# A change to a kernel

A Trainium2 kernel in Tile. Each change is traced through the code before it is run; then its result is given, and at the end why.

## The inputs

From the reference program:

~~~python
D_MODEL = 2048
BATCH = 1
SEQ = 256
DEPTH = 2
HEAD_DIM = 64
RWKV_HEADS = 12
ATTN_HEADS = 12
GMLP_GROUPS = 8
RWKV_WIDTH = RWKV_HEADS * HEAD_DIM
ATTN_WIDTH = ATTN_HEADS * HEAD_DIM
GMLP_WIDTH = GMLP_GROUPS * HEAD_DIM
MIX_WIDTH = RWKV_WIDTH + ATTN_WIDTH + GMLP_WIDTH
DECAY_LORA = 64
AICL_LORA = 64
GATE_LORA = 128
RWKV_COLS = 3 * RWKV_WIDTH + DECAY_LORA + AICL_LORA + GATE_LORA
ATTN_COLS = 3 * ATTN_WIDTH
GMLP_COLS = 2 * GMLP_WIDTH
IN_COLS = RWKV_COLS + ATTN_COLS + GMLP_COLS
DIL_PAIRS = ((128, 1), (512, 4), (2048, 16))
Q_BLOCK = 128
ROPE_THETA = 500000.0
ROT_DIM = HEAD_DIM // 4
GMLP_CHUNK = 128
D_FF = 5632
CONV_WIDTH = 3
NORM_EPS = 1e-6
GN_EPS = 1e-5
RWKV_LN_EPS = 64e-5
DECAY_SCALE = math.exp(-0.5)
NEG_INF = -1e30
kernel_name = "hybrid_rwkv7_dilated_attn_gmlp_trunk"
_drawn_inputs = setup_inputs
def setup_inputs(seed: int = 0) -> dict:
    key = jax.random.key(seed)
    keys = jax.random.split(key, 32)
    counter = [0]
    def nxt():
        kk = keys[counter[0]]
        counter[0] += 1
        return kk
    f32 = jnp.float32
    nrm = lambda shape, scale: scale * jax.random.normal(nxt(), shape, f32)
    gain = lambda shape: 1.0 + nrm(shape, 0.05)
    L, D = DEPTH, D_MODEL
    return {
        "x": jax.random.normal(nxt(), (BATCH, SEQ, D), f32),
        "positions": jnp.broadcast_to(jnp.arange(SEQ, dtype=jnp.int32), (BATCH, SEQ)),
        "norm_mix_pre": gain((L, D)),
        "norm_mix_post": gain((L, D)),
        "norm_ffn_pre": gain((L, D)),
        "norm_ffn_post": gain((L, D)),
        "w_in": nrm((L, D, IN_COLS), D ** -0.5),
        "rwkv_mu": jax.random.uniform(nxt(), (L, RWKV_COLS), f32),
        "rwkv_w0": nrm((L, RWKV_WIDTH), 1.0),
        "rwkv_w2": nrm((L, DECAY_LORA, RWKV_WIDTH), DECAY_LORA ** -0.5),
        "rwkv_a0": nrm((L, RWKV_WIDTH), 0.5),
        "rwkv_a2": nrm((L, AICL_LORA, RWKV_WIDTH), AICL_LORA ** -0.5),
        "rwkv_g2": nrm((L, GATE_LORA, RWKV_WIDTH), GATE_LORA ** -0.5),
        "rwkv_k_k": 0.85 + nrm((L, RWKV_WIDTH), 0.05),
        "rwkv_k_a": gain((L, RWKV_WIDTH)),
        "rwkv_r_k": nrm((L, RWKV_HEADS, HEAD_DIM), 0.1),
        "rwkv_ln_g": gain((L, RWKV_WIDTH)),
        "rwkv_ln_b": nrm((L, RWKV_WIDTH), 0.02),
        "attn_norm_g": gain((L, ATTN_WIDTH)),
        "gmlp_ln_g": gain((L, GMLP_WIDTH)),
        "gmlp_ln_b": nrm((L, GMLP_WIDTH), 0.02),
        "gmlp_ws": nrm((L, GMLP_GROUPS, GMLP_CHUNK, GMLP_CHUNK), GMLP_CHUNK ** -0.5),
        "gmlp_bs": 1.0 + nrm((L, GMLP_GROUPS, GMLP_CHUNK), 0.1),
        "gmlp_norm_g": gain((L, GMLP_WIDTH)),
        "w_out": nrm((L, MIX_WIDTH, D), MIX_WIDTH ** -0.5),
        "ffn_up": nrm((L, D, 2 * D_FF), D ** -0.5),
        "ffn_conv_w": nrm((L, CONV_WIDTH, 2 * D_FF), CONV_WIDTH ** -0.5),
        "ffn_conv_b": nrm((L, 2 * D_FF), 0.02),
        "ffn_down": nrm((L, D_FF, D), D_FF ** -0.5),
    }
def setup_inputs(seed=0):
    import zlib
    import numpy as np
    out = dict(_drawn_inputs(seed))
    spreads = {}
    factors = {'rwkv_k_k': 8.0, 'rwkv_ln_b': 5.201, 'gmlp_ln_g': 3.288, 'gmlp_ln_b': 8.0}
    for name, (base, spread) in spreads.items():
        noise = np.random.default_rng([zlib.crc32(name.encode()), seed]).standard_normal(out[name].shape)
        drawn = base * np.exp(spread * noise) if base else spread * noise
        out[name] = __import__('jax').numpy.asarray(drawn.astype(out[name].dtype))
    for name, factor in factors.items():
        out[name] = (out[name] * factor).astype(out[name].dtype)
    return out
~~~

## The kernel

This version passes the check below. Parts that the changes do not touch are left out, as marked.

~~~python
import math
from contextlib import ExitStack
import numpy as np
import concourse.bass as bass
import concourse.tile as tile
from concourse import mybir
from concourse._compat import with_exitstack
F32 = mybir.dt.float32
F32R = mybir.dt.float32r
F16 = mybir.dt.float16
BF16 = mybir.dt.bfloat16
I32 = mybir.dt.int32
U8 = mybir.dt.uint8
AF = mybir.ActivationFunctionType
ALU = mybir.AluOpType
AX = mybir.AxisListType
P = 128
D = 2048
S = 256
L = 2
HD = 64
RW = 768
AW = 768
GW = 512
NP = 6
RCOLS = 2560
ACOLS = 2304
GCOLS = 1024
DFF = 5632
NU = DFF // P
KT = D // P
GRP = 11
NORM_EPS = 1e-6
GN_EPS = 1e-5
LN_EPS = 64e-5
DECAY = math.exp(-0.5)
THETA = 500000.0
NEG = -1e30
OSHAPE = (128, 2, 2048)
PC = dict(npre=0, nffn=16, mu=32, a0=52, kk=58, ka=64, rk=70, an=76, gn=82, bs=86)
NPC = 94
NCV = 352
PR = dict(lng=0, lnb=768, glng=1536, glnb=2048, nmp=2560, nfp=4608)
NPR = 6656
CS = dict(ident=0, tri=128, lnc=258, ind=642, inv=644)
NCS = 652
LEVELS = [1, 2, 4, 8, 16, 32, 64]
@with_exitstack
def tile_trunk(ctx, tc, x_d, xt_d, pos_d, cst_d, lvl_d, pcol_d, pcv_d, prow_d,
               win_r, win_t, wo1, wo2, wup, wdn, w2_d, a2_d, g2_d, gws_d, out_d):
    nc = tc.nc
    V, A, G, T = nc.vector, nc.scalar, nc.gpsimd, nc.tensor
    PS = bass.MemoryType.PSUM
    NB, RB = 4, 3
    const = ctx.enter_context(tc.tile_pool(name="const", bufs=1))
    wp = ctx.enter_context(tc.tile_pool(name="wp", bufs=NB))
    sm = ctx.enter_context(tc.tile_pool(name="sm", bufs=2))
    pmm = ctx.enter_context(tc.tile_pool(name="pmm", bufs=4, space=PS))
    pmx = ctx.enter_context(tc.tile_pool(name="pmx", bufs=4, space=PS))
    ctx.enter_context(tc.manual_schedule())
    def f(ap):
        return ap.bitcast(F32)
    chunks = []
    steps = []
    live = []
    st = dict(dma=0, hi=0, lo=0, done=0)
    raws, whl, extra = {}, {}, {}
    def emit_dma(upto=1 << 30):
        while st["dma"] < min(len(chunks), st["lo"] + RB, upto):
            w = st["dma"]
            src, n = chunks[w]
            raws[w] = wp.tile([P, 1024], F32, name="raw", bufs=RB)
            nc.sync.dma_start(raws[w][:, :n], src)
            st["dma"] += 1
    def emit_hi():
        w = st["hi"]
        if w == len(chunks):
            return
        if w in extra:
            pair = extra[w]()
            if pair is None:
                return
            hi, lo = pair
        elif sum(v not in extra for v in range(st["done"], w)) < NB:
            hi = wp.tile([P, 1024], F32R, name="whi")
            lo = wp.tile([P, 1024], F32R, name="wlo")
        else:
            return
        emit_dma()
        n = chunks[w][1]
        A.copy(hi[:, :n], raws[w][:, :n])
        whl[w] = (hi, lo)
        st["hi"] += 1
    def emit_lo():
        w = st["lo"]
        if w < st["hi"]:
            n = chunks[w][1]
            hi, lo = whl[w]
            V.tensor_tensor(lo[:, :n], raws.pop(w)[:, :n], f(hi[:, :n]), op=ALU.subtract)
            st["lo"] += 1
            emit_dma()
    def weight(ahead=0):
        while st["lo"] <= st["done"] + ahead:
            emit_hi()
            emit_lo()
        return whl[st["done"] + ahead]
    def mid():
        emit_hi()
        slot()
    def weight_done():
        del whl[st["done"]]
        st["done"] += 1
        emit_lo()
    def spawn(g):
        live.append(g)
    def slot():
        for g in list(live):
            try:
                next(g)
            except StopIteration:
                live.remove(g)
    def boost():
        emit_hi()
        emit_lo()
    def drain():
        while live:
            slot()
    def step(srcs, fn):
        chunks.extend(srcs)
        steps.append(fn)
    x = const.tile([P, 2, D], F32, name="x")
    cst = const.tile([P, NCS], F32, name="cst")
    pcols = [const.tile([P, NPC], F32, name=f"pcol{l}") for l in range(L)]
    nc.scalar.dma_start(pcols[0], pcol_d[0])
    ones = const.tile([P, 1], F32, name="ones")
    V.memset(ones, 1.0)
    A.copy(const.tile([P, 1], F32, name="table"), ones)
    pos_i = const.tile([P, 2], I32, name="pos_i")
    lvl = const.tile([P, 6, P], BF16, name="lvl")
    msk = const.tile([P, 2 * P], U8, name="msk")
# ... lines 141 to 144 left out
    warm = const.tile([P, 256], BF16, name="warm")
    V.memset(warm, 0.0)
    mhalf = const.tile([P, 24], F32, name="mhalf")
    G.memset(mhalf, -0.5)
    ident_h = const.tile([P, P], F16, name="ident_h")
    sin = const.tile([P, 16], F32, name="sin")
    cos = const.tile([P, 16], F32, name="cos")
    def setup(lvl8):
# ... lines 153 to 161 left out
        pos_f = const.tile([P, 2], F32, name="pos_f")
        V.tensor_copy(pos_f, pos_i)
        ang = const.tile([P, 16], F32, name="ang")
# ... lines 165 to 168 left out
        kr = const.tile([P, 16], F32, name="kr")
        magic = 12582912.0
        for period in (2 * math.pi * 4096, 2 * math.pi):
# ... lines 172 to 175 left out
            for bits in (7, 7, 9, 0):
                if bits:
                    q = 2.0 ** (math.floor(math.log2(rest)) + 1 - bits)
                    c = math.floor(rest / q) * q
                else:
                    c = rest
                rest -= c
# ... lines 183 to 187 left out
        A.activation(cos, ang, AF.Sin, scale=0.5)
        yield
        V.tensor_tensor(cos, cos, cos, op=ALU.mult)
        V.tensor_scalar(cos, cos, -2.0, 1.0, op0=ALU.mult, op1=ALU.add)
    def rsqrt(out, ssq, scale, eps):
        n = ssq.shape[-1]
        t = sm.tile([P, 24], F32, name="rs_t")
        V.tensor_scalar(t[:, :n], ssq, scale, eps, op0=ALU.mult, op1=ALU.add)
        G.tensor_tensor(out, t[:, :n], mhalf[:, :n], op=ALU.pow)
    def sumsq(src, acc, n, junk=None):
        if junk is None:
            junk = pmx.tile([P, 512], F32, name="junk", tag="mx")[:, :n]
        A.activation(junk, src, AF.Square, accum_out=acc)
    def t_block(src, gain):
        ps = pmx.tile([P, S], F32, name="ps_t", tag="mx")
        for i in range(2):
            T.transpose(ps[:, i * P:(i + 1) * P], src(i), ident)
        ah = const.tile([P, S], F32R, name="act_hi", bufs=KT)
        al = const.tile([P, S], F32R, name="act_lo", bufs=KT)
        if gain is None:
            A.copy(ah, ps)
            V.tensor_tensor(al, ps, f(ah), op=ALU.subtract)
        else:
            A.activation(ah, ps, AF.Copy, scale=gain)
            V.scalar_tensor_tensor(al, ps, gain, f(ah), op0=ALU.mult, op1=ALU.subtract)
        return ah, al
    def big(n, name):
        return sm.tile([P, 2, ACOLS], F32, name=name, tag="big", bufs=1)[:, :, :n]
    rows_bc = {}
    ready = dict(banks=0)
    def take(n):
        while ready["banks"] + n > 4:
            slot()
        ready["banks"] += n
    def column(o, l):
        return pcols[l][:, o:o + 1]
    def split_hi(act, src, gain):
        ah = const.tile([P, S], F32R, name="act_hi", bufs=KT)
        al = const.tile([P, S], F32R, name="act_lo", bufs=KT)
        A.activation(ah, src, AF.Copy, scale=gain)
        act.append((ah, al))
    def split_lo(act, kt, src, gain):
        ah, al = act[kt]
        V.scalar_tensor_tensor(al, src, gain, f(ah), op0=ALU.mult, op1=ALU.subtract)
    def keep_warm(n):
        ps = pmx.tile([P, 256], F32, name="ps_w0", tag="mx")
        for _ in range(2 * n):
            T.matmul(ps, warm[:, :P], warm, start=True, stop=True)
    def refresh(yg, yl, rs, c, i, on_dve=True, out=False):
        cc = slice(c * 512, (c + 1) * 512)
        y = yg[:, i, cc] if c < 3 else yl[i]
        if on_dve:
            V.scalar_tensor_tensor(x[:, i, cc], y, rs[i], x[:, i, cc], op0=ALU.mult, op1=ALU.add)
        else:
            A.activation(y, y, AF.Copy, scale=rs[i])
            G.tensor_tensor(x[:, i, cc], x[:, i, cc], y, op=ALU.add)
        if out:
            nc.sync.dma_start(out_d[:, i, cc], x[:, i, cc])
    class Wave:
        def __init__(self, tiles, act):
            self.tiles, self.act = tiles, act
            self.base = st["done"]
            self.outs = [t[1]() for t in tiles]
        def part(self, kts, high):
            for kt in kts:
                for e in range(2):
                    hi, lo = weight(self.base + (e if kt < 8 else 2 + e) - st["done"])
                    c = slice(kt % 8 * P, (kt % 8 + 1) * P)
                    ah, al = self.act[kt]
                    if high:
                        T.matmul(self.outs[e], hi[:, c], ah, start=kt == 0, stop=False)
                        T.matmul(self.outs[e], lo[:, c], ah, start=False, stop=False)
                    else:
                        T.matmul(self.outs[e], hi[:, c], al, start=False, stop=kt == 15)
        def done(self):
            for t, ps in zip(self.tiles, self.outs):
                t[2](ps)
    def wave_chunks(tiles, post_in):
        if hasattr(post_in, "room"):
            for q in post_in.rooms:
                extra[len(chunks) + q] = lambda q=q: post_in.room(q)
        chunks.extend((t[0][:, h * 1024:(h + 1) * 1024], 1024) for h in range(2) for t in tiles)
    def rows_of(ss, wait=4):
        tot = ss
        if len(ss.shape) == 3:
            tot = sm.tile([P, 2], F32, name="sst")
            V.tensor_reduce(tot, ss, axis=AX.X, op=ALU.add)
        rstd = sm.tile([P, 2], F32, name="rstd")
        rsqrt(rstd, tot, 1.0 / D, NORM_EPS)
        def row():
            for _ in range(wait):
                yield
            ps = pmx.tile([P, S], F32, name="ps_b1", tag="mx")
            for i in range(2):
                T.transpose(ps[:, i * P:(i + 1) * P], rstd[:, i:i + 1].to_broadcast([P, P]), ident)
            bc = sm.tile([P, S], F32, name="bc", bufs=1)
            A.copy(bc, ps)
            rows_bc["rstd"], rows_bc["bc"] = rstd, bc
        spawn(row())
    def stat(ss, c, junk):
        for i in range(2):
            cc = slice(c * 512, (c + 1) * 512)
            sumsq(x[:, i, cc], ss[:, i, c:c + 1], 512, junk[:, i, cc])
    def opening(gain0, act, tiles):
        xt = sm.tile([P, KT, S], F32, name="xt", tag="big", bufs=1)
        def load(c):
            nc.sync.dma_start(xt[:, 4 * c:4 * c + 4], xt_d[:, 4 * c:4 * c + 4])
# ... lines 295 to 302 left out
        keep_warm(16)
        wave = Wave(tiles, act)
        for c in range(4):
            kts = range(4 * c, 4 * c + 4)
            for kt in kts:
                split_hi(act, xt[:, kt], column(PC[gain0] + kt, 0))
            for kt in kts:
                split_lo(act, kt, xt[:, kt], column(PC[gain0] + kt, 0))
            G.tensor_tensor(q[:, c], q[:, c], q[:, c], op=ALU.mult)
            wave.part(kts, True)
# ... lines 313 to 321 left out
        def stats():
# ... lines 323 to 330 left out
            ss = pmx.tile([P, 2], F32, name="ps_ss", tag="mx")
            for i in range(2):
                T.matmul(ss[:, i:i + 1], q[:, 0, i * P:(i + 1) * P], ones, start=True, stop=True)
            rows_of(ss, 2)
            lvl8 = sm.tile([P, 8 * P], F32, name="lvl8", tag="big", bufs=1)
            nc.gpsimd.dma_start(lvl8, lvl_d)
# ... lines 337 to 339 left out
            for c in range(4):
                for _ in range(12):
                    yield
                nc.scalar.dma_start(x[:, :, c * 512:(c + 1) * 512], x_d[:, :, c * 512:(c + 1) * 512])
        spawn(stats())
        wave.done()
    def boundary(l, gain0, act, post, tiles):
        if post is None:
            return opening(gain0, act, tiles)
        rows_bc.clear()
        yg, yl, rs, (early, stats), close = post
        ss = sm.tile([P, 2, 4], F32, name="ss")
        banks = {}
        def update(c, i, on_dve=True):
            if i or c not in early:
                refresh(yg, yl, rs, c, i, on_dve)
        def tr(g, i):
            if i == 0:
                banks[g] = pmm.tile([P, 2, S], F32, name="ps_t", tag="mm")
            for q in range(2):
                kt = 2 * g + q
                T.transpose(banks[g][:, q, i * P:(i + 1) * P], x[:, i, kt * P:(kt + 1) * P], ident)
        def his(g, g_):
            for kt in range(2 * g, 2 * g_ + 2):
                split_hi(act, banks[kt // 2][:, kt % 2], column(PC[gain0] + kt, l))
        def los(g, g_):
            for kt in range(2 * g, 2 * g_ + 2):
                split_lo(act, kt, banks[kt // 2][:, kt % 2], column(PC[gain0] + kt, l))
        wave = Wave(tiles, act)
        stats[1]()
        keep_warm(10)
        update(0, 0)
        update(2, 0, False)
        update(3, 0, False)
        tr(0, 0)
        tr(1, 0)
        update(0, 1)
        update(2, 1, False)
        tr(0, 1)
        tr(1, 1)
        his(0, 1)
        update(1, 0)
        update(1, 1)
        los(0, 1)
        emit_lo()
# ... lines 385 to 389 left out
        his(2, 3)
        update(3, 1)
        los(2, 3)
        wave.part(range(2, 4), True)
# ... lines 394 to 412 left out
        emit_lo()
        stat(ss, 0, yg)
        wave.part(range(10, 12), True)
        wave.part(range(8, 12), False)
        stat(ss, 1, yg)
        emit_hi()
        wave.part(range(12, 16), True)
        wave.part(range(12, 16), False)
        emit_lo()
        stat(ss, 2, yg)
        stat(ss, 3, yg)
        weight_done()
        emit_hi()
        weight_done()
        rows_of(ss)
        wave.done()
        close()
    def final(post):
        yg, yl, rs, (early, stats), close = post
        stats[1]()
        for c in (1, 2, 3, 0):
            refresh(yg, yl, rs, c, 1, c > 0, True)
        close()
    def ws_step(src, act, out, after):
        def fn():
            ps = out()
            for h in range(2):
                hi, lo = weight()
                for k in range(8):
                    kt = h * 8 + k
                    c = slice(k * P, (k + 1) * P)
                    ah, al = act[kt]
                    T.matmul(ps, hi[:, c], ah, start=kt == 0, stop=False)
                    T.matmul(ps, hi[:, c], al, start=False, stop=False)
                    T.matmul(ps, lo[:, c], ah, start=False, stop=kt == 15)
                    if k == 3:
                        mid()
                weight_done()
                if h == 0:
                    slot()
            after(ps)
            slot()
        step([(src[:, h * 1024:(h + 1) * 1024], 1024) for h in range(2)], fn)
    def as_steps(src, off, act, k0, nk, n, after, tail=0, more=False, late=0, hold=False):
        box = {}
        blocks = [(0, slice(0, n)), (1, slice(0, n))]
        if tail:
            blocks[1:] = [(1, slice(0, n // 2)), (1, slice(n // 2, n))]
        per = 1024 // n
        ds_ = [0] * (nk % per > 0) + list(range(nk % per, nk, per))
        def mm(i, sub, hi, lo, k, kt):
            ah, al = act[k0 + kt]
            ps = box["ps"][i, sub.start]
            c = slice(k * n + sub.start, k * n + sub.stop)
            t = slice(i * P, (i + 1) * P)
            T.matmul(ps, ah[:, t], hi[:, c], start=kt == 0, stop=False)
            T.matmul(ps, ah[:, t], lo[:, c], start=False, stop=False)
            T.matmul(ps, al[:, t], hi[:, c], start=False, stop=kt == nk - 1)
        def alloc():
            take(late)
            box["ps"] = {(i, sub.start): pmm.tile([P, 512], F32, name="ps_as", tag="mm")[:, :sub.stop - sub.start]
                         for i, sub in blocks}
        def chunk(d, m):
            def fn():
                if d == 0:
                    alloc()
                hi, lo = weight()
                for k in range(m):
                    for i, sub in blocks:
                        mm(i, sub, hi, lo, k, d + k)
                    if k == (m - 1) // 2:
                        mid()
                del whl[st["done"]]
                st["done"] += 1
                held = hold and d + m == nk - tail * per
                if d + m == nk:
                    if more and not held:
                        emit_hi()
                    for i, sub in blocks:
                        after(i, box["ps"][i, 0])
                if not held:
                    emit_lo()
                    if more:
# ... lines 496 to 498 left out
        def last():
            group = parts[-tail:]
            if tail == len(parts):
                alloc()
            ws = [weight(q) for q in range(tail)]
            for i, sub in blocks:
                for w, (d, m) in zip(ws, group):
                    for k in range(m):
                        mm(i, sub, *w, k, d + k)
                after(i, box["ps"][i, sub.start], sub)
            for _ in group:
                del whl[st["done"]]
                st["done"] += 1
        parts = [(d, nk % per if n_ == 0 and nk % per else per) for n_, d in enumerate(ds_)]
        res = [([(src[:, off + d * n: off + (d + m) * n], m * n)], chunk(d, m)) for d, m in parts]
        if tail:
            res[-tail:] = [(sum((r[0] for r in res[-tail:]), []), last)]
        return res
    def add(items):
        for srcs, fn in items:
            step(srcs, fn)
    def mixing(l, post_in):
        pcol = pcols[l]
        env = {}
        act, yact = [], []
        es = ExitStack()
        pair_done = [False] * NP
        stage = [0] * NP
        def col(nm, j=0):
            return pcol[:, PC[nm] + j:PC[nm] + j + 1]
        def tmp(nm, shape, bufs=2, dt=F32, tag=None):
            return env["mp"].tile(shape, dt, name=nm, tag=tag or nm, bufs=bufs)
        def rows(t, nm, *ap):
            nc.gpsimd.dma_start(t, bass.AP(tensor=prow_d.tensor, offset=prow_d.offset + l * NPR + nm,
                                           ap=[[0, P], *ap]))
            return t
        def start():
            boundary(l, "npre", act, post_in(), first)
            mp = env["mp"] = es.enter_context(tc.tile_pool(name=f"mp{l}", bufs=1))
            w2 = env["w2"] = mp.tile([P, 1024], F32, name="w2")
            queue = nc.scalar if l == 0 else nc.gpsimd
            queue.dma_start(w2[:65, :RW], w2_d[l])
            a2 = env["a2"] = mp.tile([P, 1024], F32, name="a2")[:, :RW]
            queue.dma_start(a2[64:128], a2_d[l])
            g2 = env["g2"] = mp.tile([P, RW], F32, name="g2")
            queue.dma_start(g2, g2_d[l])
            omm = env["omm"] = mp.tile([P, 20], F32, name="omm")
            G.tensor_scalar(omm, pcol[:, PC["mu"]:PC["mu"] + 20], -1.0, 1.0, op0=ALU.mult, op1=ALU.add)
            hka = env["hka"] = mp.tile([P, 2, NP], F32, name="hka")
            G.tensor_scalar(hka[:, 0], pcol[:, PC["ka"]:PC["ka"] + NP], 0.5, None, op0=ALU.mult)
            G.tensor_scalar(hka[:, 1], pcol[:, PC["ka"]:PC["ka"] + NP], -0.5, 1.0, op0=ALU.mult, op1=ALU.add)
            ha0 = env["ha0"] = mp.tile([P, NP], F32, name="ha0")
            G.tensor_scalar(ha0, pcol[:, PC["a0"]:PC["a0"] + NP], 0.5, None, op0=ALU.mult)
            rki = env["rki"] = mp.tile([P, NP, 2], F32, name="rki")
            G.tensor_tensor(rki, ind[:, None, :].to_broadcast([P, NP, 2]),
                            pcol[:, PC["rk"]:PC["rk"] + NP, None].to_broadcast([P, NP, 2]), op=ALU.mult)
            env["wa"] = mp.tile([P, S], F32, name="wa")
            env["glo"] = mp.tile([P, S], F32, name="glo")
            env["sig"] = mp.tile([P, 2, RW], F32, name="sig")
            env["vt"] = mp.tile([P, 2, RW], F32, name="vt")
            env["bon"] = mp.tile([P, 2, 12], F32, name="bon")
            spl = mp.tile([P, D], F32R, name="spl", tag="rows")
# ... lines 561 to 563 left out
            for nm, nb, shape in (("St", 2, [P, 2, HD]), ("A", 1, [P, 4, P]), ("Aqb", 2, [P, 4, P]),
                                  ("Aak", 2, [P, 4, P]), ("Aqk", 2, [P, 4, P])):
                for b in range(nb):
                    t = mp.tile(shape, F32, name=f"{nm}{b}", tag=nm, bufs=nb)
                    G.memset(t, 0.0)
                    env[nm, b] = t
        def shifted(ps, t, out, done, counted):
            while "bc" not in rows_bc or env.get("shifts", 0) == 2:
                yield
            env["shifts"] = env.get("shifts", 0) + 1
            o = out()
            while o is None:
                yield
                o = out()
            p = tmp("p", [P, S])
            V.tensor_tensor(p, ps, rows_bc["bc"], op=ALU.mult)
            ready["banks"] -= counted
            yield
            A.activation(o, p, AF.Copy, scale=env["omm"][:, t:t + 1])
            yield
            V.scalar_tensor_tensor(o[:, 1:], p[:, :S - 1], col("mu", t), o[:, 1:], op0=ALU.mult, op1=ALU.add)
            env["shifts"] -= 1
            if done is not None:
                yield
                yield from done()
        def rw(t, out, done=None, pool=None):
            def alloc():
                if pool is None:
                    take(1)
                return (pool or pmm).tile([P, 512], F32, name="ps_r", tag="mx" if pool else "mm")[:, :S]
            return (win_r[l, t], alloc,
                    lambda ps: spawn(shifted(ps, t, out, done, pool is None)))
        def rw_tile(t, out, done=None):
            src, alloc, after = rw(t, out, done)
            ws_step(src, act, alloc, after)
        def lora_w():
            for _ in range(4 * l):
                yield
            lora1 = tmp("lora1", [P, S], tag="kk")[:65]
# ... lines 603 to 606 left out
            for i in range(2):
                for h in range(2):
                    ps = pmx.tile([P, 384], F32, name="ps_w", tag="mx")
# ... lines 610 to 615 left out
        def lora_g():
            glo = env["glo"]
            A.activation(glo, glo, AF.Tanh, scale=0.5)
            V.tensor_scalar(glo, glo, 0.5, 0.5, op0=ALU.mult, op1=ALU.add)
            yield
        def bc4(m):
            return m[:, None, :].to_broadcast([P, 4, P])
        def bc2(m):
            return m[:, None, :].to_broadcast([P, 2, P])
        mst, min_ = msk[:, 0:P], msk[:, P:2 * P]
        krv = {}
        def pair(j):
            k, r, v = krv[j]
            sig, vt, Y, wa, a2 = env["sig"], env["vt"], env["sig"], env["wa"], env["a2"]
            jc = slice(j * P, (j + 1) * P)
            while not (env.get("sig_ok") and ready.get("tables")) or (j > 0 and stage[j - 1] < 1):
                yield
            cs = pmx.tile([P, 2, 256], F32, name="ps_c", tag="mx")
            for c in range(2):
                T.matmul(cs[:, c, :129], sig[:, c, jc], tri, start=True, stop=True)
            EL = tmp("EL", [P, 2, 129])
            EN = tmp("EN", [P, 2, 129])
# ... lines 638 to 644 left out
            pa = pmx.tile([P, S], F32, name="ps_a", tag="mx")
            T.matmul(pa, a2[64:128, jc], wa[64:128], start=True, stop=True)
            pn = pmx.tile([P, 2, 2], F32, name="ps_n", tag="mx")
# ... lines 648 to 660 left out
            rb = tmp("rb", [P, 2, 2, HD], 3, tag="t")
            V.tensor_copy(rb, rn.rearrange("p (a b) -> p a b", a=2)[:, :, :, None].to_broadcast([P, 2, 2, HD]))
            yield
            pb = pmx.tile([P, S], F32, name="ps_b", tag="mx")
            for c in range(2):
                T.transpose(pb[:, c * P:(c + 1) * P], rb[:, c].rearrange("p a b -> p (a b)"), ident)
            pv = pmx.tile([P, 2, P], F32, name="ps_v", tag="mx")
            for c in range(2):
                T.transpose(pv[:, c], v[:, c * P:(c + 1) * P], ident)
            V.tensor_tensor(kk, kk, pb, op=ALU.mult)
            A.copy(vt[:, :, jc], pv)
            rk = tmp("rk", [P, S], 3, tag="t")
            G.tensor_tensor(rk, r, kp, op=ALU.mult)
            yield
            AR = tmp("AR", [P, 2, 2, P])
# ... lines 676 to 682 left out
            prk = pmx.tile([P, 2, 2], F32, name="ps_rk", tag="mx")
# ... lines 684 to 690 left out
            ARf = AR.rearrange("p c q t -> p c (q t)")
            while j > 0 and stage[j - 1] < 1.5:
                yield
            def high(src):
                for h in range(2):
                    A.copy(Sp[hs[h], h], src[hs[h]])
            def low(src):
                for h in range(2):
                    V.tensor_tensor(Sp[hs[1 - h], h], src[hs[h]], f(Sp[hs[h], h]), op=ALU.subtract)
            def products(ps):
                for h in range(2):
                    for c in range(2):
                        T.matmul(ps[h][:, c], Sp[:, h, c], Mv[:, h, c], start=True, stop=False)
                        T.matmul(ps[h][:, c], Sp[hs[h], h, c], Lo[hs[h], c], start=False, stop=True)
# ... lines 705 to 721 left out
            ps1 = [pmx.tile([P, 2, 2 * P], F32, name="ps_1", tag="mx") for _ in range(2)]
# ... lines 723 to 732 left out
            X = tmp("X", [P, 4, P], 2, F16)
            M = tmp("M", [P, 4, P], 3, F16, "MQ")
# ... lines 735 to 738 left out
            pk = pmx.tile([P, 2, P], F32, name="ps_k", tag="mx")
# ... lines 740 to 744 left out
            ps3 = [pmx.tile([P, 2, 2 * P], F32, name="ps_3", tag="mx") for _ in range(2)]
# ... lines 746 to 750 left out
            px = pmx.tile([P, 4, P], F32, name="ps_x", tag="mx")
# ... lines 752 to 754 left out
            M = tmp("M", [P, 4, P], 3, F16, "MQ")
# ... lines 756 to 758 left out
            def empty():
                q = tmp("Q", [P, 4, P], 3, F16, "MQ")
                G.memset(q, 0.0)
                return q
            Qn = empty()
            for b in range(1, 6):
                nb = LEVELS[b]
                def half(t, e, u=slice(0, 4)):
                    v = t[:, u].rearrange("p u (n e b) -> p u n e b", e=2, b=nb)[:, :, :, e]
                    return v.rearrange("p u n b -> p (u n) b")
                def unit(ps, u):
                    return ps[:, u:u + 1].rearrange("p u (n b) -> p (u n) b", b=nb)
                def whole(ps):
                    return ps.rearrange("p u (n b) -> p (u n) b", b=nb)
                pq = pmx.tile([P, 4, HD], F32, name="ps_q", tag="mx")
                Q = Qn
# ... lines 775 to 777 left out
                if b < 5:
                    M = tmp("M", [P, 4, P], 3, F16, "MQ")
                    V.tensor_tensor(M, Ah, bc4(lvl[:, b + 1]), op=ALU.mult)
                yield
                pd = pmx.tile([P, 2, 4, HD], F32, name="ps_dx", tag="mx")
# ... lines 783 to 792 left out
            pq = pmx.tile([P, 4, P], F32, name="ps_q", tag="mx")
            for u in range(4):
                T.matmul(pq[dn, u, up], Ah[up, u, dn], X[up, u, up], start=True, stop=True)
            Q = tmp("Q", [P, 4, P], 3, F16, "MQ")
            A.copy(Q[dn, :, up], pq[dn, :, up])
            yield
            pd = pmx.tile([P, 4, P], F32, name="ps_dx", tag="mx")
# ... lines 800 to 805 left out
            px = pmx.tile([P, 4, P], F32, name="ps_x2", tag="mx")
# ... lines 807 to 814 left out
            R = tmp("R", [P, 4, P], 3, F16, "MQ")
# ... lines 816 to 818 left out
            px = pmx.tile([P, 4, P], F32, name="ps_x3", tag="mx")
# ... lines 820 to 822 left out
            for c in range(2):
                vs = [vt[:, c, j * P + h * HD: j * P + (h + 1) * HD] for h in range(2)]
                pr = pmx.tile([P, 2, HD], F32, name="ps_rr", tag="mx")
# ... lines 826 to 828 left out
                if c:
                    ps = pmx.tile([P, 2, 2, HD], F32, name="ps_r2", tag="mx")
# ... lines 831 to 838 left out
                pu = pmx.tile([P, 2, HD], F32, name="ps_u", tag="mx")
                for h in range(2):
                    T.matmul(pu[:, h], Xf[:, 2 * h + c], Rr[:, h], start=True, stop=True)
                U = tmp("U", [P, 2, HD])
                A.mul(U, pu, -1.0)
                yield
                py = pmx.tile([P, 2, HD], F32, name="ps_y", tag="mx")
# ... lines 846 to 848 left out
                if c == 0:
                    pst = pmx.tile([P, 2, HD], F32, name="ps_s", tag="mx")
# ... lines 851 to 864 left out
        def rwkv_post(hf):
# ... lines 866 to 869 left out
            Y4 = Yh.rearrange("p c (h d) -> p c h d", d=HD)
            def bc(ap):
                return ap.rearrange("p (c h) -> p c h", c=2)[:, :, :, None].to_broadcast([P, 2, 6, HD])
            mu = tmp("gmu", [P, 12])
# ... lines 874 to 882 left out
            sqs = [pmx.tile([P, 512], F32, name="gsq", tag="mx")[:, :384] for i in range(2)]
# ... lines 884 to 901 left out
            for i in range(2):
                yield
                ps = pmx.tile([P, 384], F32, name="ps_g", tag="mx")
# ... lines 905 to 929 left out
        def attention():
# ... lines 931 to 937 left out
            def head_pair(j):
                qT = tmp("qT", [P, 2, S], tag="AR")
                pss = [pmx.tile([P, S], F32, name="ps_qt", tag="mx") for _ in range(2)]
# ... lines 941 to 946 left out
                ps = [pmx.tile([P, 3, P], F32, name="ps_sc", tag="mx") for _ in range(2)]
# ... lines 948 to 969 left out
                for h in range(2):
                    pt = pmx.tile([P, 3, P], F32, name="ps_pt", tag="mx")
# ... lines 972 to 977 left out
                po = pmx.tile([P, 2, 2, HD], F32, name="ps_o", tag="mx")
# ... lines 979 to 1015 left out
        def gmlp():
# ... lines 1017 to 1022 left out
            v4 = vv.rearrange("p c (g d) -> p c g d", d=HD)
            def bc(ap):
                return ap.rearrange("p (c h) -> p c h", c=2)[:, :, :, None].to_broadcast([P, 2, 8, HD])
            def rb_(nm):
                o = dict(glng=0, glnb=GW)[nm]
                return prow[:, o:o + GW]
# ... lines 1029 to 1035 left out
            sqs = [pmx.tile([P, 512], F32, name="gsq2", tag="mx") for i in range(2)]
# ... lines 1037 to 1052 left out
            for b in range(2):
                ps = pmx.tile([P, 4, 2, HD], F32, name="ps_gm", tag="mx")
# ... lines 1055 to 1111 left out
        def outk(j, which):
            def out():
                if (j >= 2 and not pair_done[j - 2]) or len(krv.get(j, [])) < which:
                    return None
                krv.setdefault(j, []).append(tmp("krv"[which], [P, S]))
                return krv[j][-1]
            return out
        SP_ = 4
# ... lines 1120 to 1128 left out
        def pre1():
            while not all(pair_done):
                slot()
            while not env.get("post", None) and not (env.get(("post", 0)) and env.get(("post", 1))):
                slot()
            Y = env["sig"]
            for j in range(NP):
                yact.append(t_block(lambda i: Y[:, i, j * P:(j + 1) * P], None))
        def pre1b():
            while not env.get("attn"):
                slot()
            for j in range(NP):
                yact.append(t_block(lambda i: env["o"][j // 2][:, i, j % 2 * P:(j % 2 + 1) * P], col("an", j)))
            env["yacc"] = big(D, "yacc")
        def pre2():
            while not env.get("gmlp"):
                slot()
            for j in range(4):
                yact.append(t_block(lambda i: env["zu"][i][:, j * P:(j + 1) * P], col("gn", j)))
            env["gated"] = True
            env["grow"] = rows(tmp("gmp", [P, D], 1, tag="rows"), PR["nmp"], [1, D])
            env["ssq"] = sm.tile([P, 2, 5], F32, name="ssq", bufs=1)
            env["spare"] = lambda: tmp("yl", [P, 512], tag="Aqb")
        def evac1(n):
            def after(i, ps):
                A.copy(env["yacc"][:, i, n * 512:(n + 1) * 512], ps)
            return after
        step([], pre1)
# ... lines 1157 to 1160 left out
        def get(nm):
            return lambda: env[nm]
        for n in range(4):
            add(as_steps(wo2[l], n * 2048, yact, 12, 4, 512, evac_last(n, get("yacc"), get("ssq"), get("grow"), env, ()),
                         tail=2 * (n == 3), more=n >= 1, hold=n == 2))
        def room(q):
            if not env.get("gated"):
                return None
            if q == 1:
                return [tmp("xw", [P, 1024], dt=F32R, bufs=1, tag=t) for t in ("w2", "a2")]
            return [tmp("xw", [P, 2 * RW], dt=F32R, bufs=1, tag=t)[:, :1024] for t in ("sig", "vt")]
        def finish():
            drain()
            return env["yacc"], env["yl"], env["rs"], env["fin"], es.close
        finish.room, finish.rooms = room, (1, 2)
        return finish
    def evac_last(n, yacc, ssq, grow, env, early, out=False):
        def after(i, ps, sub=slice(0, 512)):
            c = slice(n * 512 + sub.start, n * 512 + sub.stop)
            q = n + (sub.start > 0)
            ya, ss = yacc()[:, i, c], ssq()[:, i]
            V.tensor_tensor(ya, ya, ps, op=ALU.add)
            sumsq(ya, ss[:, q:q + 1], sub.stop - sub.start)
            if n < 3:
                G.tensor_tensor(ya, ya, grow()[:, c], op=ALU.mult)
                return
            if q == 3 + i:
                yl = env["spare"]()
                env.setdefault("yl", []).append(yl)
                c = slice(n * 512, (n + 1) * 512)
                (V if early or i else G).tensor_tensor(yl, yacc()[:, i, c], grow()[:, c], op=ALU.mult)
            if i == 0:
                head = env["head"] = sm.tile([P, 2], F32, name="head")
                V.tensor_reduce(head, ssq()[:, :, :3], axis=AX.X, op=ALU.add)
                V.tensor_scalar(head, head, D * NORM_EPS, None, op0=ALU.add)
            head = env["head"][:, i:i + 1]
            if q == 3 and i == 1 and not early:
                env["fin"][1][0]()
            if q == 4:
                V.tensor_tensor(head, head, ss[:, 3:4], op=ALU.add)
            if q == 3 + i:
                rs = sm.tile([P, 1], F32, name=f"rstd2_{i}")
                env.setdefault("rs", []).append(rs)
                def stats():
                    t = sm.tile([P, 24], F32, name="rs_t")[:, :1]
                    V.tensor_scalar(t, ss[:, q:q + 1], head, 1.0 / D, op0=ALU.add, op1=ALU.mult)
                    G.tensor_tensor(rs, t, mhalf[:, :1], op=ALU.pow)
                env.setdefault("fin", (early, []))[1].append(stats)
                if i == 0:
                    if early:
                        stats()
                    else:
                        emit_lo()
                    emit_hi()
# ... lines 1215 to 1217 left out
    def ffn(l, post_in):
        pcol = pcols[l]
        env = {}
        act = []
        es = ExitStack()
        ng = NU // GRP
        groups = {}
        def cw(tap, t):
            return env["pcv"][:, tap * 88 + t:tap * 88 + t + 1]
        def cb(t):
            return cw(3, t)
        def start():
            boundary(l, "nffn", act, post_in(), first)
            fp = env["fp"] = es.enter_context(tc.tile_pool(name=f"fp{l}", bufs=1))
            env["pcv"] = fp.tile([P, NCV], F32, name="pcv")
            nc.gpsimd.dma_start(env["pcv"], pcv_d[l])
            env["grow"] = fp.tile([P, D], F32, name="growf")
            nc.gpsimd.dma_start(env["grow"], bass.AP(tensor=prow_d.tensor,
                                                     offset=prow_d.offset + l * NPR + PR["nfp"],
                                                     ap=[[0, P], [1, D]]))
            env["yacc"] = big(D, "yaccf")
            env["ssq"] = sm.tile([P, 2, 5], F32, name="ssq", bufs=1)
            env["spare"] = lambda: fp.tile([P, 512], F32, name="yl", tag="pu", bufs=2)
        def conv(u, ps):
            g, q = divmod(u, GRP)
            fp = env["fp"]
            if q == 0:
                groups[g] = [fp.tile([P, GRP, S], F32R, name=n, bufs=2) for n in ("hh", "hl")]
            hh, hl = groups[g]
            while "bc" not in rows_bc:
                yield
            p = fp.tile([P, 2, S], F32, name="pu", bufs=2)
            if isinstance(ps, list):
                for e in range(2):
                    V.tensor_tensor(p[:, e], ps[e], rows_bc["bc"], op=ALU.mult)
            else:
                V.tensor_tensor(p, ps, rows_bc["bc"][:, None, :].to_broadcast([P, 2, S]), op=ALU.mult)
            yield
            cv = []
            for e in range(2):
                c = fp.tile([P, S], F32, name=f"cv{e}", bufs=2)
                A.activation(c, p[:, e], AF.Identity, bias=cb(e * NU + u), scale=cw(2, e * NU + u))
                cv.append(c)
            yield
            for e in range(2):
                t = e * NU + u
                c = cv[e]
                V.scalar_tensor_tensor(c[:, 1:], p[:, e, :S - 1], cw(1, t), c[:, 1:], op0=ALU.mult, op1=ALU.add)
                V.scalar_tensor_tensor(c[:, 2:], p[:, e, :S - 2], cw(0, t), c[:, 2:], op0=ALU.mult, op1=ALU.add)
                if e == 0:
                    yield
            A.activation(cv[0], cv[0], AF.Gelu_apprx_tanh)
            yield
            G.tensor_tensor(cv[1], cv[0], cv[1], op=ALU.mult)
            yield
            A.copy(hh[:, q], cv[1])
            yield
            G.tensor_tensor(hl[:, q], cv[1], f(hh[:, q]), op=ALU.subtract)
        def unit(u):
            box = {}
            def alloc():
                box["ps"] = pmx.tile([P, 2, S], F32, name="ps_up", tag="mx")
                return box["ps"][:, 0]
            return [(wup[l, 2 * u], alloc, lambda ps: None),
                    (wup[l, 2 * u + 1], lambda: box["ps"][:, 1], lambda ps: spawn(conv(u, box["ps"])))]
        def up(g):
            for q in range(1 if g == 0 else 0, GRP):
                for src, alloc, after in unit(g * GRP + q):
                    ws_step(src, act, alloc, after)
        pss = []
        def alloc0():
            pss.append(pmx.tile([P, 2, S], F32, name="ps_up", tag="mx")[:, 0])
            return pss[-1]
        first = [(wup[l, 0], alloc0, lambda ps: None), (wup[l, 1], alloc0, lambda ps: spawn(conv(0, pss)))]
        wave_chunks(first, post_in)
        steps.append(start)
        def down(g):
            hk = []
            def pre():
                if g == ng - 1:
                    drain()
                hh, hl = groups[g]
                hk.extend((hh[:, k], hl[:, k]) for k in range(GRP))
            step([], pre)
            for n in range(4):
                def after(i, ps, n=n):
                    ya = env["yacc"][:, i, n * 512:(n + 1) * 512]
                    if g == 0:
                        A.copy(ya, ps)
                    else:
                        V.tensor_tensor(ya, ya, ps, op=ALU.add)
                if g == ng - 1:
                    after = evac_last(n, lambda: env["yacc"], lambda: env["ssq"], lambda: env["grow"], env,
                                      (0, 2) if l < L - 1 else (0, 1, 2, 3), l == L - 1)
                add(as_steps(wdn[l], (g * 4 + n) * GRP * 512, hk, 0, GRP, 512, after,
                             tail=(g == ng - 1 and n == 3) * (3 if l < L - 1 else 4), more=g == ng - 1 and n >= 2))
        up(0)
        for g in range(ng):
# ... lines 1316 to 1318 left out
        def room(q):
            return [env["fp"].tile([P, 1024], F32R, name=n, bufs=3) for n in ("xhi", "xlo")] if "fp" in env else None
        def finish():
            drain()
            return env["yacc"], env["yl"], env["rs"], env["fin"], es.close
        finish.room, finish.rooms = room, (0, 1, 2)
        return finish
    post = lambda: None
    close = []
    for l in range(L):
        fin = mixing(l, post)
        post = ffn(l, fin)
    step([], lambda: final(post()))
    for fn in steps:
        fn()
# ... lines 1334 to 1356 left out
def layout(inp):
# ... lines 1358 to 1360 left out
    r["x"] = np.ascontiguousarray(g["x"].reshape(2, P, D).transpose(1, 0, 2))
    r["xt"] = np.ascontiguousarray(g["x"].reshape(S, KT, P).transpose(2, 1, 0))
    r["pos"] = np.ascontiguousarray(g["positions"].reshape(2, P).T)
    r["cst"], r["lvl"] = shape_constants()
    def cols(a):
        return a.reshape(a.shape[0], -1, P).transpose(0, 2, 1)
    c0 = 3 * RW
    order = np.concatenate([np.arange(c0, c0 + 128), np.arange(c0 + 128, c0 + 256), np.arange(RW, 2 * RW),
                            np.arange(0, RW), np.arange(2 * RW, 3 * RW)])
    conv = g["ffn_conv_w"]
    r["pcol"] = np.ascontiguousarray(np.concatenate(
        [cols(g["norm_mix_pre"]), cols(g["norm_ffn_pre"]), cols(g["rwkv_mu"][:, order]), cols(g["rwkv_a0"]),
         cols(g["rwkv_k_k"]), cols(g["rwkv_k_a"]), cols(g["rwkv_r_k"].reshape(L, RW)), cols(g["attn_norm_g"]),
         cols(g["gmlp_norm_g"]), g["gmlp_bs"].transpose(0, 2, 1)], axis=2))
    r["pcv"] = np.ascontiguousarray(np.concatenate(
        [cols(conv[:, 0]), cols(conv[:, 1]), cols(conv[:, 2]), cols(g["ffn_conv_b"])], axis=2))
    r["prow"] = np.ascontiguousarray(np.concatenate(
        [g["rwkv_ln_g"], g["rwkv_ln_b"], g["gmlp_ln_g"], g["gmlp_ln_b"], g["norm_mix_post"], g["norm_ffn_post"]], 1))
    def ws(w):
        n = w.shape[2] // P
        return np.ascontiguousarray(w.reshape(L, KT, P, n, P).transpose(0, 3, 2, 1, 4)).reshape(L, n, P, KT * P)
    def kt_block(w):
        return w.reshape(L, -1, P, w.shape[2]).transpose(0, 2, 1, 3).reshape(L, P, -1)
    w = g["w_in"]
    r["win_r"] = ws(w[:, :, order])
# ... lines 1386 to 1401 left out
_ORDER = ["x", "xt", "pos", "cst", "lvl", "pcol", "pcv", "prow", "win_r", "win_t", "wo1", "wo2", "wup", "wdn",
          "w2", "a2", "g2", "gws"]
def kernel(**inputs):
# ... lines 1405 to 1409 left out
    for name in _ORDER:
        a = np.ascontiguousarray(r[name])
        arrays[f"in_{name}_dram"] = a
        args.append(nc.dram_tensor(f"in_{name}_dram", a.shape, mybir.dt.from_np(a.dtype), kind="ExternalInput").ap())
    args.append(nc.dram_tensor("out_0_dram", OSHAPE, F32, kind="ExternalOutput").ap())
# ... lines 1415 to 1419 left out
~~~

## The check

Each version is built for the chip and then run in the instruction-level simulator with its race detector on. The run must end, and the outputs must be finite and agree with the reference within bounds. A version can fail by a data race, a semaphore race, a deadlock, NaN or inf, wrong values, a read of memory that it has not written, or a refusal by the build. The simulator fills memory that was never written with NaN and refuses most reads of bytes that still belong to an earlier tile. Tile gives a tile its slot at its first write; tiles of one tag take their slots in the order in which the code first writes them, while other ready work may be reordered; a deadlock over slots is found when the kernel is built.

## Change 1, to the kernel above

~~~diff
--- before.py
+++ after.py
@@ -198,12 +198,17 @@
         if junk is None:
             junk = pmx.tile([P, 512], F32, name="junk", tag="mx")[:, :n]
         A.activation(junk, src, AF.Square, accum_out=acc)
+    both = {}
+    def act_tile():
+        t = const.tile([P, 2 * S], F32R, name="act", bufs=KT)
+        ah, al = t[:, :S], t[:, S:]
+        both[id(ah)] = t, ah
+        return ah, al
     def t_block(src, gain):
         ps = pmx.tile([P, S], F32, name="ps_t", tag="mx")
         for i in range(2):
             T.transpose(ps[:, i * P:(i + 1) * P], src(i), ident)
-        ah = const.tile([P, S], F32R, name="act_hi", bufs=KT)
-        al = const.tile([P, S], F32R, name="act_lo", bufs=KT)
+        ah, al = act_tile()
         if gain is None:
             A.copy(ah, ps)
             V.tensor_tensor(al, ps, f(ah), op=ALU.subtract)
@@ -222,8 +227,7 @@
     def column(o, l):
         return pcols[l][:, o:o + 1]
     def split_hi(act, src, gain):
-        ah = const.tile([P, S], F32R, name="act_hi", bufs=KT)
-        al = const.tile([P, S], F32R, name="act_lo", bufs=KT)
+        ah, al = act_tile()
         A.activation(ah, src, AF.Copy, scale=gain)
         act.append((ah, al))
     def split_lo(act, kt, src, gain):
@@ -247,7 +251,7 @@
         def __init__(self, tiles, act):
             self.tiles, self.act = tiles, act
             self.base = st["done"]
-            self.outs = [t[1]() for t in tiles]
+            self.outs = [t[1]()[:, :S] for t in tiles]
         def part(self, kts, high):
             for kt in kts:
                 for e in range(2):
@@ -442,9 +446,8 @@
                     kt = h * 8 + k
                     c = slice(k * P, (k + 1) * P)
                     ah, al = act[kt]
-                    T.matmul(ps, hi[:, c], ah, start=kt == 0, stop=False)
-                    T.matmul(ps, hi[:, c], al, start=False, stop=False)
-                    T.matmul(ps, lo[:, c], ah, start=False, stop=kt == 15)
+                    T.matmul(ps, hi[:, c], both[id(ah)][0], start=kt == 0, stop=False)
+                    T.matmul(ps[:, S:], lo[:, c], ah, start=False, stop=kt == 15)
                     if k == 3:
                         mid()
                 weight_done()
@@ -576,7 +579,12 @@
                 yield
                 o = out()
             p = tmp("p", [P, S])
-            V.tensor_tensor(p, ps, rows_bc["bc"], op=ALU.mult)
+            if ps.shape[-1] > S:
+                A.copy(p, ps[:, S:])
+                V.tensor_tensor(p, p, ps[:, :S], op=ALU.add)
+                V.tensor_tensor(p, p, rows_bc["bc"], op=ALU.mult)
+            else:
+                V.tensor_tensor(p, ps, rows_bc["bc"], op=ALU.mult)
             ready["banks"] -= counted
             yield
             A.activation(o, p, AF.Copy, scale=env["omm"][:, t:t + 1])
@@ -590,7 +598,7 @@
             def alloc():
                 if pool is None:
                     take(1)
-                return (pool or pmm).tile([P, 512], F32, name="ps_r", tag="mx" if pool else "mm")[:, :S]
+                return (pool or pmm).tile([P, 512], F32, name="ps_r", tag="mx" if pool else "mm")
             return (win_r[l, t], alloc,
                     lambda ps: spawn(shifted(ps, t, out, done, pool is None)))
         def rw_tile(t, out, done=None):
@@ -1251,7 +1259,13 @@
                 for e in range(2):
                     V.tensor_tensor(p[:, e], ps[e], rows_bc["bc"], op=ALU.mult)
             else:
-                V.tensor_tensor(p, ps, rows_bc["bc"][:, None, :].to_broadcast([P, 2, S]), op=ALU.mult)
+                for e in range(2):
+                    A.copy(p[:, e], ps[e][:, S:])
+                    V.tensor_tensor(p[:, e], p[:, e], ps[e][:, :S], op=ALU.add)
+                    while e == 0 and "done" not in ps:
+                        yield
+                yield
+                V.tensor_tensor(p, p, rows_bc["bc"][:, None, :].to_broadcast([P, 2, S]), op=ALU.mult)
             yield
             cv = []
             for e in range(2):
@@ -1275,18 +1289,18 @@
             G.tensor_tensor(hl[:, q], cv[1], f(hh[:, q]), op=ALU.subtract)
         def unit(u):
             box = {}
-            def alloc():
-                box["ps"] = pmx.tile([P, 2, S], F32, name="ps_up", tag="mx")
-                return box["ps"][:, 0]
-            return [(wup[l, 2 * u], alloc, lambda ps: None),
-                    (wup[l, 2 * u + 1], lambda: box["ps"][:, 1], lambda ps: spawn(conv(u, box["ps"])))]
+            def alloc(e):
+                box[e] = pmx.tile([P, 512], F32, name="ps_up", tag="mx")
+                return box[e]
+            return [(wup[l, 2 * u], lambda: alloc(0), lambda ps: spawn(conv(u, box))),
+                    (wup[l, 2 * u + 1], lambda: alloc(1), lambda ps: box.update(done=True))]
         def up(g):
             for q in range(1 if g == 0 else 0, GRP):
                 for src, alloc, after in unit(g * GRP + q):
                     ws_step(src, act, alloc, after)
         pss = []
         def alloc0():
-            pss.append(pmx.tile([P, 2, S], F32, name="ps_up", tag="mx")[:, 0])
+            pss.append(pmx.tile([P, 512], F32, name="ps_up", tag="mx")[:, :S])
             return pss[-1]
         first = [(wup[l, 0], alloc0, lambda ps: None), (wup[l, 1], alloc0, lambda ps: spawn(conv(0, pss)))]
         wave_chunks(first, post_in)
~~~

### Trace

**Step 1, the hunks in order.**
- `act_tile`: one `const` tile `[P, 512]` F32R under tag "act" with 16 bufs replaces "act_hi" and "act_lo"; `both[id(ah)]` keeps the whole tile.
- `t_block` and `split_hi`: both take their halves from `act_tile()`.
- `Wave.__init__`: each output is sliced to `[:, :S]`.
- `ws_step`: one 512-wide matmul `hi × (ah|al)`, then `lo × ah` into `ps[:, S:]`.
- `shifted`: a wide `ps` is folded as right half plus left half, then multiplied by bc.
- `rw` alloc: returns all 512 columns of its bank.
- `conv`: the dict branch folds each of two banks, with a wait on "done" between them.
- `unit`: two `[P, 512]` tiles of tag "mx" per unit where one `[P, 2, S]` stood; conv is spawned after the first half.
- `alloc0`: same bank size, different shape.

**Step 2, activation tiles.** The old cost was 16 × (1024 + 1024) bytes; the new one is 16 × 2048, so space is equal. Could `id(ah)` collide or miss? `both` stores `ah` itself, so the object stays alive, and `act.append((ah, al))` hands on that same object. `al` is written by `split_lo` or by the tensor ops in `t_block` before a ws_step reads the joint tile. The rwkv, attention and gmlp outputs make 6 + 6 + 4 = 16 tiles, the same count as KT. The key lookup holds.

**Step 3, the arithmetic in `ws_step`.** At kt=0 the 512-wide matmul with `start=True` clears the bank's bits and writes columns 0..511. `lo × ah` then adds onto columns 256..511. At kt=7 and kt=15 both accumulate. Left holds hi·ah, right holds hi·al + lo·ah, and their sum equals the old three products. Does the left half lacking a stop matter? The Trainium skill's PSUM page says the last flag behaves the same as no flag. The output is 512 fp32, one bank exactly, and the moving operand is 512 wide, which is the limit.

**Step 4, `shifted`.** Tiles from the wave come in as 256 columns, so `ps.shape[-1] > S` is false and the old line runs. Tiles from `rw_tile` are 512 wide: `A.copy(p, ps[:, S:])`, then the add of `ps[:, :S]`, with one PSUM input on VectorE. `ready["banks"] -= counted` still comes after the last read of ps. These tiles are in `pmm`, one bank each as before, so that count is unchanged.

**Step 5, conv's dict branch.** With u=1, `box` is a dict, so the list test fails. `ps[0]` is read after its step has ended, since the spawn is in that step's `after`. `while e == 0 and "done" not in ps` holds the read of `ps[1]` until the second step's `after` sets "done". No read precedes its writer. GpSimd is not involved in these PSUM reads.

**Step 6, how many "mx" slots are live at the start of an FFN?** `pmx` has `bufs=4`, and tag "mx" is shared by `ps_up`, `ps_b1` and `ps_w0`. Run `boundary` for ffn of layer 0: post is not None, so `rows_bc.clear()` runs and "bc" is absent.

`Wave(...)` makes pss[0] and pss[1]. `keep_warm(10)` writes `ps_w0`, which has no reader and is free after its matmuls. The printed wave parts write pss[0] and pss[1]. At the end `rows_of(ss)` spawns `row` with wait=4, and `wave.done()` spawns `conv(0, pss)`. After that `close()` and the tile requests of `start` follow, and no `slot()` is printed there. Lines 394 to 412 of `boundary` are left out, but they come before `rows_of`, so they cannot advance this `row`.

**Step 7, run the slots by hand.** The next steps come from `up(0)`, q=1.
- Step 2u=2: `alloc(0)` gives box[0], first written at kt=0. In h=0, `mid()` is slot 1, then `if h == 0: slot()` is slot 2. In h=1, `mid()` is slot 3. `after` spawns conv(1, box), then the trailing `slot()` is slot 4.
- `row` yields at slots 1, 2, 3 and 4 (`range(4)`). conv(0) sits at `while "bc" not in rows_bc`, and conv(1) sits there too from slot 4.
- Step 2u+1=3: `alloc(1)` gives box[1], written by the matmuls of k=0..3. Live "mx" tiles are pss[0], pss[1], box[0], box[1]: four. `ps_w0` gave back its slot to make this fit.
- At k==3 `mid()` is slot 5. `row` goes on: `ps = pmx.tile(... name="ps_b1", tag="mx")`, then transposes into it. That is a fifth tile.

**Step 8, can any of the four be released before `ps_b1`?** pss[0] and pss[1] are read by conv(0) in `V.tensor_tensor(p[:, e], ps[e], rows_bc["bc"], ...)`, which is emitted only after `rows_bc["bc"]` exists and reads bc itself. bc is written by `A.copy(bc, ps)` out of `ps_b1`. box[0] is read by conv(1), whose code sits behind the same "bc" test. box[1] still receives its matmuls of kt=4..15, and is read by conv(1) only after "done". None of the four can end before `ps_b1` has been written, and `ps_b1` has no slot until one ends.

**Step 9, is the count consistent with the passing code?** Before, unit 1 held one tile for both halves, so pss[0], pss[1], one `ps_up` and `ps_b1` made exactly four. The change adds one, which gives five. The new early fold of `ps[0]` in conv would give a bank back sooner, but the bc test stands before it, so it does not help here.

**Step 10, other places.** In later units bc is present, so box[0] is folded during the second half. The mixing layers put their `rw_tile` outputs in `pmm` and do not gain an "mx" tile from this change.

**Step 11, weighing.** The numerics, the act keys and the operand rules all close. The slot cycle of steps 7 and 8 is met in the first FFN on every schedule, because pss[0] and pss[1] are tied to the fifth tile's write through data, and the remaining accesses of box[0] and box[1] stand behind it in the code order that `tc.manual_schedule()` fixes on each engine. Since a deadlock over slots is found when the kernel is built, the forecast is a deadlock reported at the build.

Verdict before the run: it deadlocks (chance of passing: 5 in 100).

### Result

The version deadlocked.

~~~text
DeadlockException: Deadlock detected!
Tile ps_b1_5698 (needed by I-5699, InstMatmult from kernel.py::286) is waiting for a slot of tag 'mx' of pool 'pmx' (bufs=4); all of that tag's slots are held by ps_up_5367, ps_up_5368, ps_up_5639, ps_up_5686.
Tile raw_5718 (needed by I-5719, InstDMACopy from kernel.py::73) is waiting for a slot of tag 'raw' (without tag= or offset=, a tile's tag is its name) of pool 'wp' (bufs=3); all of that tag's slots are held by raw_5621, raw_5662, raw_5684.
If the tiles on a line above must be live at the same time, raise bufs= for their tag or give some of them another tag.
  line 1429, in kernel: with tile.TileContext(nc) as tc:
~~~

## Trying a fix

Steps 7 and 8 found it: ps_b1_5698 is the row transpose's target, and the four ps_up tiles 5367, 5368, 5639, 5686 are pss[0], pss[1], box[0], box[1]. The row must be emitted one slot earlier, before box[1].

~~~diff
--- before.py
+++ after.py
@@ -429,5 +429,5 @@
         emit_hi()
         weight_done()
-        rows_of(ss)
+        rows_of(ss, 3 if gain0 == "nffn" else 4)
         wave.done()
         close()
~~~

With three yields, row runs at slot 4, the trailing slot of box[0]'s step. There ps_b1 is the fourth tile, and conv(0) and conv(1) then read their banks in that same slot, so box[1] finds one free. Two p tiles fit bufs=2. The mixing wait in `boundary` stays at 4. The remaining risk is a fault hidden by the build stop, chiefly in left-out lines or in the split accumulation. Chance of passing: 83 in 100.

The patched version passed the check.

The run confirms that the slot cycle is gone and that the values, with the split accumulation, agree in the simulator; the patched version was not run on a chip. The patch cures the fault and keeps the whole change. It gives up one slot of delay between `rows_of` and the row's transposes. "The row must be emitted one slot earlier" is too strong: `ps_b1` in a bank outside tag "mx" would also break the cycle.

## Why change 1 failed

Tile frees a slot only after its tile's last access. A tile whose readers wait for a value therefore cannot give its slot to the tile through which that value is made.

Before the change, `box["ps"] = pmx.tile([P, 2, S], ...)` kept both halves of a unit in one bank. Two banks of the wave, that one and the row's bank filled the four slots exactly, so the delay `wait=4` was safe with no bank to spare.

On a chip. The build stops while the instructions are being ordered, so no program exists and nothing reaches a chip.

The trace in hindsight. The forecast was right, by the true cause; steps 6 to 8 decided it. Step 8's "None of the four can end before" holds: each reader stands behind bc. Step 6 set aside the left-out lines 394 to 412 of `boundary` because they come before `rows_of`, and the holders that the message names agree with its count.

Step 10's "In later units bc is present" was not needed for the verdict. Step 11's "on every schedule" holds for the order in which the failing version emits its code; the patched version changes that order and passes. The failing build left the arithmetic of steps 3 to 5 untested; the patched version keeps those lines and its values pass.

To carry over. When a change adds a live tile to a shared tag, as by splitting one PSUM tile into two, count the tiles alive at the moment the value they wait for needs its own slot of that tag, above all in the first unit after a value such as bc is cleared.
